# A change to a kernel

A Trainium2 kernel in raw Bass. Each change is traced through the code before it is run; then its result is given, and at the end why.

## The inputs

From the reference program:

~~~python
D_MODEL = 1024
BATCH = 1
SEQ = 256
DEPTH = 2
D_FF = 2816
FFN_HALF = 0.5
DN_HEAD_DIM = 128
DN_HEADS = D_MODEL // 128
DN_WIDTH = DN_HEADS * DN_HEAD_DIM
DN_CONV = 4
DN_CHUNK = 64
SB_HEAD_DIM = 128
SB_HEADS = D_MODEL // 128
SB_WIDTH = SB_HEADS * SB_HEAD_DIM
SB_BLOCK = 128
IN_SIZES = (3 * DN_WIDTH, DN_WIDTH, DN_HEADS, DN_HEADS, SB_WIDTH, SB_WIDTH, SB_WIDTH, D_MODEL, D_MODEL)
N_IN = 4 * DN_WIDTH + 2 * DN_HEADS + 3 * SB_WIDTH + 2 * D_MODEL
RMS_EPS = 1e-6
L2_EPS = 1e-6
GRID_W = 64
Q_BLOCK = 128
ROPE_THETA = 10000.0
EPS = 1e-6
MLA_HEADS = 6
MLA_NOPE = 64
MLA_ROPE = 32
MLA_V = 64
MLA_Q_RANK = 256
MLA_KV_RANK = 128
GQA_HEADS = 6
GQA_KV_HEADS = 2
GQA_DIM = 64
GMLP_GROUPS = 4
GMLP_DIM = 64
GMLP_CHUNK = 128
W_A = MLA_HEADS * MLA_V
W_B = GQA_HEADS * GQA_DIM
W_C = GMLP_GROUPS * GMLP_DIM
D_MIX = W_A + W_B + W_C
IN_SPLITS = (MLA_Q_RANK, MLA_KV_RANK, MLA_ROPE, W_B, GQA_KV_HEADS * GQA_DIM, GQA_KV_HEADS * GQA_DIM, 2 * W_C)
D_IN = 1568
MEM_HEADS = 4
def setup_inputs(seed=0):
    out = dict(first_inputs(seed))
    for name, value in second_inputs(seed + 1).items():
        if name != "x":
            out[name + "_2"] = value
    return out
def setup_inputs(seed=0):
    import zlib
    import numpy as np
    out = dict(_drawn_inputs(seed))
    spreads = {}
    factors = {'mla_q_norm_2': 3.368,
     'gqa_q_norm_2': 4.169,
     'gqa_k_norm_2': 4.681,
     'gmlp_v_norm_2': 3.744,
     'gmlp_b_s_2': 4.189,
     'mem_x_norm_2': 8.0,
     'mem_kv_norm_2': 8.0,
     'ffn_conv_b_2': 8.0}
    for name, (base, spread) in spreads.items():
        noise = np.random.default_rng([zlib.crc32(name.encode()), seed]).standard_normal(out[name].shape)
        drawn = base * np.exp(spread * noise) if base else spread * noise
        out[name] = __import__('jax').numpy.asarray(drawn.astype(out[name].dtype))
    for name, factor in factors.items():
        out[name] = (out[name] * factor).astype(out[name].dtype)
    return out
~~~

## The kernel

This version passes the check below. Parts that the changes do not touch are left out, as marked.

~~~python
from contextlib import ExitStack
from itertools import chain
import numpy as np
import concourse.bass as bass
from concourse import mybir
F32 = mybir.dt.float32
F32R = mybir.dt.float32r
ALU = mybir.AluOpType
ACT = mybir.ActivationFunctionType
AX_X = mybir.AxisListType.X
P = 128
D = 1024
S = 256
ST = S // P
KB = D // P
DFF = 2816
FB = DFF // P
NCH = FB // 2
DEPTH = 2
RING = 3
# ... lines 21 to 30 left out
FFN_UNITS = 3 * NCH
# ... lines 32 to 41 left out
CONSTS = ["ident", "ones", "halves", "tri", "rot", "chunk", "inv0", "inv1", "inv2", "inv3", "inv4", "inv5",
# ... lines 43 to 49 left out
def constants():
# ... lines 51 to 57 left out
    put("halves", (j // 64 == i // 64).astype(np.float32))
# ... lines 59 to 63 left out
    put("chunk", ((j // CHUNK == i // CHUNK) & (j <= i)).astype(np.float32))
# ... lines 65 to 67 left out
    before = (j < i).astype(np.float32)
# ... lines 69 to 99 left out
    def link(self, ins):
        self.n += 1
        ins.then_inc(self.sem, 1)
        self.eng.wait_ge(self.sem, self.n)
# ... lines 104 to 109 left out
DELTA_DVE = Steps(["diff", "lt", "m0"]
                  + sum([[f"m{i + 1}" if i + 1 < LEVELS else "tok"] + ([f"x{i}"] if i + 1 < LEVELS else []) + [f"y{i}"]
                         for i in range(LEVELS)], [])
                  + ["s0", "v1", "s1", "v2", "s2", "v3", "o"])
SB_PE = Steps(["z", "tri", "pv"])
SB_ACT = Steps(["soft", "w", "o"])
SB_DVE = Steps(["nsp", "ex", "o"])
ROWS_ACT = Steps(["ln", "eg"])
ROWS_DVE = Steps(["g", "beg", "cols"])
def scores_order(n):
    return ["s0"] + sum([[f"t{i}"] + ([f"s{i + 1}"] if i + 1 < n else []) + [f"v{i}"] for i in range(n)], [])
M2_BATCHES = 6
M2_SEG_AFTER = 3
M2_PE = Steps(["sums", "wst", "rope", "qrope", "s0", "mix"] + scores_order(M2_BATCHES)[1:])
M2_ACT = Steps(["sq", "gv", "rs", "wst", "gelu", "vrs", "qa", "kv", "e0"]
               + sum([[f"pt{b}"] + ([f"e{b + 1}"] if b + 1 < M2_BATCHES else []) + (["seg2", "seg0"] if b == M2_SEG_AFTER else [])
                      for b in range(M2_BATCHES)], []) + ["seg1"])
M2_DVE = Steps(["gn", "cn", "kpe", "gr", "qr", "vn", "mix", "mx0"]
               + sum([([f"mx{b + 1}"] if b + 1 < M2_BATCHES else []) + [f"o{b}"] for b in range(M2_BATCHES)], []))
ME_BATCHES = 2
ME_ORDER = [f"{kind}{b}" for kind in "stv" for b in range(ME_BATCHES)]
ME_PE = Steps(ME_ORDER)
ME_ACT = Steps([f"{kind}{b}" for kind in ("e", "pt", "oh") for b in range(ME_BATCHES)])
ME_DVE = Steps(["q0", "q1"] + [f"{kind}{b}" for kind in ("mx", "pn", "ol") for b in range(ME_BATCHES)])
TURN_BANKS, ROW_BANK = (2, 3, 4, 5), 6
# ... lines 135 to 141 stand in the diff
FIRST = [("b", 0), ("a", 0), ("sv", 0)] + pair_units(0) + [("sv", 1)]
DELTA_BG = [pair_units(1) + [("sv", 2), ("sv", 3)], pair_units(2) + [("sq", 0), ("sk", 0)],
            pair_units(3) + [("sq", 1), ("sk", 1), ("ga", 0)],
            [("sq", 2), ("sk", 2), ("ga", 1), ("ga", 2), ("gb", 0), ("gb", 1), ("gb", 2)]]
SB_BG = [[("sq", 3), ("sk", 3), ("ga", 3), ("gb", 3), ("gb", 3.5)], [("wa", c) for c in range(4)]]
LAST = [("wb", c) for c in range(4)] + [("wo", c) for c in range(4)]
MIX1_ORDER = FIRST + sum(DELTA_BG, []) + sum(SB_BG, []) + LAST
MIX1_UNITS = len(MIX1_ORDER)
BANK_UNITS = ((MIX1_UNITS + 1) // 2, MIX1_UNITS // 2)
PARTS = 4
WARM = 20
PIECES = 4
DELTA_WEIGHT = [2, 3, 2] + [1] * 10 + [1.3, 1, 1, 1, 1, 1, 1, 1.5, 2]
SB_WEIGHT = [4, 3, 0]
def plan(units, weights):
    parts = [(u, i) for u in units for i in range(PARTS)]
    ends = [round(len(parts) * sum(weights[:i + 1]) / sum(weights)) for i in range(len(weights))]
    return [parts[a:b] for a, b in zip([0] + ends, ends)]
numbers = lambda units: [MIX1_ORDER.index(u) for u in units]
DELTA_PLAN = sum((plan(numbers(units), DELTA_WEIGHT) for units in DELTA_BG), [])
SB_PLAN = plan(numbers(SB_BG[0]), SB_WEIGHT) + plan(numbers(SB_BG[1]), 3 * SB_WEIGHT)
MEM_PLAN = plan(range(9, 13), [4] + [{"s": 1.5, "t": 0.3, "v": 1.5}[step[0]] for step in scores_order(M2_BATCHES)])
LAYER1_TURNS = (2 * FFN_UNITS + MIX1_UNITS) // RING
def mix1_unit(r):
    kind, c = MIX1_ORDER[r]
# ... lines 167 to 176 left out
def build_program(nc, a, const, out):
    ctx = ExitStack()
    with ctx:
# ... lines 180 to 183 left out
        ps = ctx.enter_context(nc.psum_tensor("ps", [P, 8, 512], F32))
# ... lines 185 to 188 left out
        hT_both = sb("hT", [P, 2, KB, S], F32R)
# ... lines 190 to 223 left out
        act_parts, last_act = ([o[:, i:i + 2, :].rearrange("p a n -> p (a n)") for o in (o_h, o_l)] for i in (0, 2))
# ... lines 225 to 238 left out
        def halves(bank):
            return ps[:, bank:bank + 2, 0:S]
        def in_one(bank):
            return ps[:, bank, :].rearrange("p (k n) -> p k n", n=S)
# ... lines 243 to 251 left out
        hi_ready, lo_ready, unit_done = sem("hi_ready"), sem("lo_ready"), sem("unit_done")
# ... lines 253 to 257 left out
        half_done, memory_half, gate_scaled = sem("half_done"), sem("memory_half"), sem("gate_scaled")
        sil_ready, gate_used, up_used, act_ready = (sem(n) for n in ("sil_ready", "gate_used", "up_used", "act_ready"))
# ... lines 260 to 270 left out
        act_own, dve_own = sem("act_own"), sem("dve_own")
# ... lines 272 to 286 left out
        def _(sp):
            def load(b, k, src, kk, n):
# ... lines 289 to 291 left out
                dst = raw[:, slot, 0:kk * n].rearrange("p (k n) -> p k n", k=kk)
                sp.dma_start(dst, src).then_inc(raw_loaded[slot], 16)
            def load_heads(b, k, src):
# ... lines 295 to 297 left out
                dst = raw[:, slot, 0:4 * 384].rearrange("p (k j h e) -> p k j h e", k=4, j=3, h=2)
                src = src.rearrange("o (k p) (h j e) -> p (o k) h j e", p=P, h=2, j=3)
                for h in range(2):
                    for j in range(3):
                        done = heads_loaded[k % 2] if h + j else raw_loaded[slot]
                        sp.dma_start(dst[:, :, j, h, :], src[:, :, h, j, :]).then_inc(done, 16)
# ... lines 304 to 307 left out
            def ffn(w_in, w_out, l, b, between=None):
                gate = lambda k, c, bb=0: load(b + bb, k, cols(w_in, l, 256 * c, 256), 8, 256)
                up = lambda k, c, bb=0: load(b + bb, k, cols(w_in, l, DFF + 256 * c, 256), 8, 256)
                down = lambda k, c, bb=0: load(b + bb, k, rows(w_out, l, 256 * c, 256), 2, D)
                gate(0, 0), up(1, 0), gate(2, 1), up(3, 1), down(4, 0)
                if between is not None:
                    between()
                with sp.Fori(1, NCH - 1) as j:
                    gate(2, j + 1, j), up(3, j + 1, j), down(4, j, j)
                down(2, NCH - 1, NCH - 1)
# ... lines 318 to 326 left out
            for l in range(DEPTH):
                b = LAYER1_TURNS * l
                ffn("ffn1_w_in", "ffn1_w_out", l, b, rest_of_constants if l == 0 else None)
                for r in range(MIX1_UNITS):
                    kind, _, c0, n = mix1_unit(r)
                    w = {"wa": "w_branch_a", "wb": "w_branch_b", "wo": "w_out"}.get(kind, "w_in")
                    load(b + NCH, r, cols(w, l, c0, n), 8, n)
                ffn("ffn2_w_in", "ffn2_w_out", l, b + (FFN_UNITS + MIX1_UNITS) // RING, next_vectors if l + 1 < DEPTH else None)
            with sp.Fori(0, DEPTH) as l:
# ... lines 336 to 352 left out
                for j in range(3):
                    dst = stage[44 * (j % 2):44 * (j % 2) + 44, 1 + j // 2, :]
                    sp.dma_start(dst, taps[j]).then_inc(vec_loaded, 16)
# ... lines 356 to 371 left out
                ffn("ffn_w_up_2", "ffn_w_down_2", l, b + MIX2_UNITS // RING)
# ... lines 373 to 394 left out
        def _(pe):
            pe.sem_inc(unit_done, RING)
# ... lines 397 to 403 left out
            def product(dst, pairs, first=True, last=True):
                n = 0
                for (ah, al), (bh, bl) in pairs:
                    for s, m in ((ah, bh), (al, bh), (ah, bl)):
                        ins = mm(dst, s, m, start=first and n == 0, stop=last and n == 3 * len(pairs) - 1)
                        n += 1
                return ins
            def feature_major(b, k, src, bank, q=None):
                arrived(b, k)
                wh, wl = weights(k, KB, 256)
                for i in range(2):
                    for c in range(KB):
                        if q is not None and i == 0 and c % 2 == 0:
                            pe.wait_ge(h_ready, 4 * q + (c // 2 + 1))
                        ins = product(ps[:, bank, i * S:(i + 1) * S],
                                      [((wh[:, c, i * P:(i + 1) * P], wl[:, c, i * P:(i + 1) * P]), (src[0][:, c, :], src[1][:, c, :]))],
                                      c == 0, c == KB - 1)
                return ins
            def token_major(b, k, src, dst, n=256, kk=8, c0=0, w=256):
                arrived(b, k)
                wh, wl = weights(k, kk, n)
                for t in range(ST):
                    tt = slice(t * P, (t + 1) * P)
                    ins = product(dst(t), [((src[0][:, c, tt], src[1][:, c, tt]), (wh[:, c, c0:c0 + w], wl[:, c, c0:c0 + w])) for c in range(kk)])
# ... lines 428 to 438 left out
            hT, oT = (hT_h, hT_l), (o_h, o_l)
# ... lines 440 to 459 left out
            def feature_part(b, k, bank, q, k0, k1, landed=True):
# ... lines 461 to 464 left out
                    for c in range(k0, k1):
                        if i == 0 and c % 2 == 0:
                            pe.wait_ge(h_ready, 4 * q + (c // 2 + 1))
                        for n, (wt, src) in enumerate(((wh, hT_h), (wl, hT_h), (wh, hT_l))):
                            ins = mm(ps[:, bank, i * S:(i + 1) * S], wt[:, c, i * P:(i + 1) * P], src[:, c, :],
                                     start=(i, c, n) == (0, 0, 0), stop=(c, n) == (KB - 1, 2), skip_group_check=True)
                if k1 == KB:
                    ins.then_inc(unit_done, 1)
            def turn_row(e, bank):
                pe.wait_ge(diag_ready, e + 1)
                ins = mm(ps[:, bank, 0:S], cc("ones"), diag, start=True, stop=True)
                ins.then_inc(row_turned, 1)
            def enter(e, n, q, b, units, banks, row_bank, early, landed=True):
                (u0, bank0), (u1, bank1) = units
                split_at = 2 * early
                feature_part(b, u0, bank0, q, 0, split_at, landed)
                if early < 4:
                    pe.wait_ge(x_ready, updates(n))
                    for g in range(early, 4):
                        turn(g, banks[g])
                    feature_part(b, u1, bank1, q, 0, split_at)
                    turn_row(e, row_bank)
                    feature_part(b, u0, bank0, q, split_at, KB)
                    feature_part(b, u1, bank1, q, split_at, KB)
# ... lines 489 to 495 stand in the diff
                def down(bb, k, first, last):
                    arrived(bb, k)
                    wh, wl = weights(k, 2, D)
                    act_h, act_l = last_act if last else act_parts
                    for at, (n, t) in enumerate(PIECE_ORDER):
                        if last and at == 3 and next_n is not None:
                            pe.wait_ge(x_ready, 4 * next_n + 2)
                            for g in range(2):
                                turn(g, AFTER_FFN_BANKS[g])
                        pairs = []
                        for i in range(2):
                            c = slice(i * S + t * P, i * S + (t + 1) * P)
                            e = slice(n * 512, (n + 1) * 512)
                            pairs.append(((act_h[:, c], act_l[:, c]), (wh[:, i, e], wl[:, i, e])))
                        ins = product(ps[:, 4 + 2 * t + n, :], pairs, first, last)
                        if last and at < 3:
# ... lines 512 to 526 stand in the diff
                pe.wait_ge(vec_loaded, loads)
                for i in range(tiles):
                    ins = nc.tensor.transpose(ps[:, bank, i * P:(i + 1) * P], stage[:, i, :], ident)
                ins.then_inc(vec_taken, 1)
            def quarters(b, r, src, bank, n=256, by_token=False, q=None):
                arrived(b, r)
                w = weights(r, KB, n)
                work = []
                for i in range(ST if by_token else n // P):
                    blk = slice(i * P, (i + 1) * P)
                    for k in range(KB):
                        if by_token:
                            pair = tuple(v[:, k, blk] for v in src), tuple(v[:, k, :] for v in w)
                        else:
                            pair = tuple(v[:, k, blk] for v in w), tuple(v[:, k, :] for v in src)
                        work.append((ps[:, bank, i * S:(i + 1) * S], pair, k))
                for part in range(PARTS):
                    for dst, pair, k in work[len(work) * part // PARTS:len(work) * (part + 1) // PARTS]:
                        if q is not None and k % 2 == 0:
                            pe.wait_ge(h_ready, 4 * q + (k // 2 + 1))
                        ins = product(dst, [pair], k == 0, k == KB - 1)
                    if part == PARTS - 1:
                        ins.then_inc(unit_done, 1)
                    yield
            def unit1_parts(l, b, r, q=None):
# ... lines 552 to 557 left out
                return quarters(b, r, oT if kind in ("wa", "wo") else hT, bank, n, kind in ("wo", "sv"), q)
            def merged_first(l, b, r, bank):
# ... lines 560 to 570 left out
                ins.then_inc(unit_done, 1)
# ... lines 572 to 580 left out
            def delta(l, c):
# ... lines 582 to 666 left out
                for p, (i, t) in enumerate(probs):
                    dst = ps[:, 6 + i, t * P:(t + 1) * P]
                    mm(dst, of(u_v, p), of(attn, p), start=True, stop=False)
# ... lines 670 to 714 left out
            def with_units(steps, todo, parts):
                unit = None
                for at, _ in enumerate(steps):
                    for r, part in todo[at] if at < len(todo) else ():
                        if part == 0:
                            unit = parts(r)
# ... lines 721 to 744 left out
            for l in range(DEPTH):
# ... lines 746 to 756 left out
                ffn(2 * l, b, sil_ready, 2 * NCH * l)
                transposes(3 * l + 1, l)
                mixer1(l, b + NCH, 3 * l + 1)
# ... lines 760 to 762 left out
                ffn(2 * l + 1, b2, sil_ready, 2 * NCH * l + NCH, 3 * l + 3 if l + 1 < DEPTH else None)
# ... lines 764 to 770 left out
            def mixer2(l, b, q):
# ... lines 772 to 774 left out
                feature_major(b, 0, hT, 0, q).then_inc(unit_done, 1)
# ... lines 776 to 779 left out
                product(ps[0:96, 1, S:2 * S], [(col(w, c, 64, 96), hb(c)) for c in range(KB)]).then_inc(unit_done, 1)
                pe.wait_ge(h_ready, 4 * q + 8)
                for u in (2, 3):
# ... lines 783 to 789 left out
                    ins.then_inc(unit_done, 1)
# ... lines 791 to 797 left out
                ins.then_inc(unit_done, 1)
                gmlp = lambda u: token_major(b, u, hT, lambda t: ps[:, u + 1, t * S:(t + 1) * S]).then_inc(unit_done, 1)
# ... lines 800 to 805 left out
                mm(ps[:, 2, :], cc("halves"), flat(kT[:, 3:5, :]), start=True, stop=True)
                mm(ps[:, 3, :], cc("halves"), flat(kT[:, 5:7, :]), start=True, stop=True).then_inc(m2_pe, 1)
# ... lines 808 to 822 left out
                ins.then_inc(unit_done, 1)
# ... lines 824 to 833 left out
                ins.then_inc(unit_done, 1)
# ... lines 835 to 839 left out
                def attention():
                    yield
                    for step in scores_order(M2_BATCHES):
# ... lines 843 to 866 left out
                        else:
                            wa(f"pt{beta}")
                            buf = (qT[:, 4:8, :], zT[:, 0:4, :])[beta % 2]
                            for i in range(2):
                                for t in range(ST):
                                    dst = ps[:, bank, (i * ST + t) * 64:(i * ST + t + 1) * 64]
                                    for kt in range(ST):
# ... lines 874 to 878 left out
                                        ins = mm(dst, buf[:, i * ST + kt, t * P:(t + 1) * P], val, start=kt == 0, stop=kt == ST - 1)
# ... lines 880 to 898 left out
            def memory(l, b, q):
# ... lines 900 to 927 left out
                        ins.then_inc(me_pe, 1)
                wv(f"ol{ME_BATCHES - 1}")
                for m in range(2):
                    arrived(b, 19 + m)
                    wh, wl = weights(19 + m, 4, 512)
                    for t in range(ST):
                        if (m, t) == (1, 1):
                            pe.wait_ge(x_ready, 4 * (n + 1) + 2)
                            for g in range(2):
                                turn(g, TURN_BANKS[g])
                        tt_ = slice(t * P, (t + 1) * P)
                        ins = product(ps[:, 4 + 2 * m + t, :], [((o_h[:, c, tt_], o_l[:, c, tt_]), (wh[:, c, :], wl[:, c, :])) for c in range(4)])
                        if (m, t) == (1, 0):
                            ins.then_inc(memory_half, 1)
                    ins.then_inc(unit_done, 1)
            with pe.Fori(0, DEPTH) as l:
                b = LAYER2_TURNS * l + DEPTH * LAYER1_TURNS
                q = 5 * l + 3 * DEPTH
                n = 3 * l + 3 * DEPTH
                pe.wait_ge(x_ready, updates(n))
                columns(16 * V2_LOADS * l + 16 * (V1_LOADS * DEPTH + V2_LOADS), 3, 7)
                transposes(q, 3 * l + DEPTH)
                transposes(q + 1, 3 * l + (DEPTH + 1), memx, 4)
                mixer2(l, b, q)
# ... lines 952 to 958 stand in the diff
            fn = nc.scalar.activation
            LOGS = "natural_log_exp_and_others"
            def split(b, k, width=UNIT):
                slot = k % RING
                act.wait_ge(raw_loaded[slot], 16 * b + 16 * (k // RING + 1))
                act.wait_ge(unit_done, RING * b + (k + 1))
                fn(hi[:, slot, 0:width], raw[:, slot, 0:width], ACT.Copy).then_inc(hi_ready, 1)
            def mix_split(b, r):
                split(b, r, mix1_width(r))
            def rsqrt(dst, src, scale, to=None):
                own.link(fn(dst, src, ACT.Ln, bias=eps_t[:, 0:1], scale=scale))
                return fn(dst, dst, ACT.Exp, scale=-0.5)
            def stats(src, n, junk=junk):
                for t in range(ST):
                    act.wait_ge(x_ready, 4 * n + (3 + t))
                    own.link(fn(junk[:, t, :], src[:, t, :], ACT.Square, accum_out=ss[:, t:t + 1]))
                    rsqrt(rstd[:, t:t + 1], ss[:, t:t + 1], 1.0 / D).then_inc(rstd_ready, 1)
            def high_pair(q, g, gain, dst, bank):
                act.wait_ge(tr_ready, 4 * q + (g + 1))
                for i in range(2):
                    k = 2 * g + i
                    ins = fn(dst[:, k, :], ps[:, bank, i * S:(i + 1) * S], ACT.Copy, scale=gain(k))
                ins.then_inc(hh_ready, 1)
            def high(q, gain, dst, bank=0):
                for g in range(4):
                    high_pair(q, g, gain, dst, bank + g)
            def squares(n):
                act.wait_ge(x_ready, updates(n))
                for t in range(ST):
                    ins = fn(junk[:, t, :], x[:, t, :], ACT.Square, accum_out=ss[:, t:t + 1])
                own.link(ins)
            def diagonal():
                own.link(rsqrt(rstd[:, 0:ST], ss[:, 0:ST], 1.0 / D))
                for t in range(ST):
                    ins = fn(diag[:, t * P:(t + 1) * P], ident, ACT.Copy, scale=rstd[:, t:t + 1])
                ins.then_inc(diag_ready, 1)
            def take_row(e, bank):
                act.wait_ge(row_turned, e + 1)
# ... lines 997 to 1006 stand in the diff
                F0 = NCH * f
                def silu(j, src=halves(GATE_PAIR)):
                    act.wait_ge(gate_scaled, F0 + j + 1)
                    fn(sil.rearrange("p (k n) -> p k n", n=S), src, ACT.Silu).then_inc(sil_ready, 1)
                silu(0, in_one(bank_of_first))
                split(b, 4)
                split(b, 5)
                silu(1)
                split(b, 6)
                with act.Fori(1, NCH - 2) as j:
                    split(b + j, 4)
                    split(b + j, 5)
                    silu(j + 1)
                    split(b + j, 6)
                split(b + (NCH - 2), 4)
                split(b + (NCH - 2), 5)
                silu(NCH - 1)
            def evac1(l, r):
                kind, c, _, n = mix1_unit(r)
                bank = r % 2
                v = ps[:, bank, 0:2 * n].rearrange("p (k n) -> p k n", n=S)
                arena = {"z": zT, "sq": qT, "sk": kT, "ga": zT, "gb": vT}
                if kind == "sv":
                    dst = tok[:, :, S * c:S * (c + 1)]
                elif kind in arena:
                    dst = arena[kind][:, int(2 * c):int(2 * c) + n // P, :]
                else:
                    return
                act.wait_ge(unit_done, RING * b_of(l) + (r + RING + 1))
                fn(dst, v, ACT.Copy).then_inc(bank_free[bank], 1)
            def b_of(l):
                return LAYER1_TURNS * l + NCH
# ... lines 1039 to 1091 left out
            def stick(l, c):
# ... lines 1093 to 1107 left out
                if c == 1:
                    for chunk in (3, 3.5):
                        freed(l, MIX1_ORDER.index(("gb", chunk)))
# ... lines 1111 to 1120 left out
                if c == 0:
                    act.wait_ge(unit_done, RING * b_of(l) + (MIX1_ORDER.index(("gb", 3.5)) + RING + 1))
# ... lines 1123 to 1147 left out
            def mixer1(l, b):
                mix_split(b, 2)
                act.wait_ge(unit_done, RING * b + (0 + RING + 1))
# ... lines 1151 to 1171 left out
            def first_high(gain):
                for g in range(4):
                    c = slice(g * UNIT // 4, (g + 1) * UNIT // 4)
                    if g == 0:
                        act.wait_ge(raw_loaded[0], 16)
                        act.wait_ge(unit_done, 1)
# ... lines 1178 to 1182 left out
            for l in range(DEPTH):
# ... lines 1184 to 1203 left out
                ffn(2 * l, b)
                act.preload_act_table_set(LOGS)
                mix_split(b + NCH, 0)
                mix_split(b + NCH, 1)
                stats(x, 3 * l + 1)
                high(3 * l + 1, gain1(V1_MIX), hT_h)
                mixer1(l, b + NCH)
# ... lines 1211 to 1217 left out
                ffn(2 * l + 1, b2, AFTER_MIX_GATE)
            def done(b, r):
                act.wait_ge(unit_done, RING * b + (r + RING + 1))
# ... lines 1221 to 1223 left out
            def mixer2(l, b):
# ... lines 1225 to 1278 left out
                def mem_out(r):
                    m = (r - 9) % 2
                    done(b, r)
                    dst = mem_k[:, 2 * m:2 * m + 2, :] if r < 11 else mem_v[:, :, S * m:S * (m + 1)]
                    fn(dst, two(ps[:, 7 - m, :]), ACT.Copy).then_inc(mem_kv, 1)
# ... lines 1284 to 1309 left out
                        for i in range(2 * ST):
                            ins = fn(pbuf[:, i * S:(i + 1) * S], ps[:, 2 * w + i // ST, (i % ST) * S:(i % ST + 1) * S], ACT.Exp,
                                     bias=negmax[:, w, i:i + 1], scale=scale(beta), accum_out=psum_p[:, w, i:i + 1])
                        sig(ins)
                    elif kind == "t":
                        wp(step)
                        sig(fn(pts[w], ps[:, bank[w]:bank[w] + 2, :].rearrange("p b (k n) -> p (b k) n", n=S), ACT.Copy))
                    else:
                        after(beta)
                    yield
            def memory(l, b, n, q):
                wp = lambda name: act.wait_ge(me_pe, ME_PE.at(l, name))
                wv = lambda name: act.wait_ge(me_dve, ME_DVE.at(l, name))
                sig = lambda ins: ins.then_inc(me_act, 1)
                two = lambda v: v.rearrange("p (k n) -> p k n", n=S)
                two_next(b, 15)
                high_pair(q + 3, 0, gain2(V2_MEMX), hT_h, MEMORY_BANKS[0])
                two_next(b, 16)
                for g in range(1, 3):
                    high_pair(q + 3, g, gain2(V2_MEMX), hT_h, MEMORY_BANKS[g])
                enter(2 * l + 2 * DEPTH, n, q + 3, gain2(V2_MEMX), MEMORY_BANKS, MEMORY_ROW, 3, lambda i: split(b, 19 + i))
                def out_high(beta):
                    wp(f"v{beta}")
                    sig(fn(o_h[:, 2 * beta:2 * beta + 2, :], two(ps[:, 2 * beta, :]), ACT.Copy))
                for _ in attention(ME_ORDER, wp, wv, sig, lambda n: P ** -0.5, (kT[:, 4:8, :], zT[:, 0:4, :]), (4, 6), out_high):
# ... lines 1335 to 1357 stand in the diff
                own.restart()
                b = LAYER2_TURNS * l + DEPTH * LAYER1_TURNS
                n, q = 3 * l + 3 * DEPTH, 5 * l + 3 * DEPTH
                act.preload_act_table_set(LOGS)
                act.wait_ge(mem_loaded, 16 * l + 16)
                for t in range(ST):
                    own.link(fn((sqf, rsf)[t], memx[:, t, :], ACT.Square, accum_out=ss[:, 6 + t:7 + t]))
                    rsqrt(rstd[:, 6 + t:7 + t], ss[:, 6 + t:7 + t], 1.0 / D).then_inc(mem_rstd, 1)
                split(b, 0)
                split(b, 1, MIX2_WIDTHS[1])
                stats(x, n)
                act.wait_ge(vec_ready, l + (DEPTH + 1))
                high(q, gain2(V2_MIX), hT_h)
                high(q + 1, gain2(V2_MEMKV), o_h, 4)
                mixer2(l, b)
                high(q + 2, gain2(V2_ON), o_h)
                for r in range(13, 15):
                    two_next(b, r)
                memory(l, b, n + 1, q)
                bf = b + MIX2_UNITS // RING
                split(bf, 0)
                split(bf, 1)
                for g in range(2):
                    high_pair(q + 4, g, gain2(V2_FFN), hT_h, TURN_BANKS[g])
                enter(2 * l + (2 * DEPTH + 1), n + 2, q + 4, gain2(V2_FFN), TURN_BANKS, ROW_BANK, 2, lambda i: split(bf, 2 + i))
                conv_ffn(l, bf)
            stats(x, 6 * DEPTH)
        @block.vector
        def _(dve):
# ... lines 1387 to 1403 left out
            def by_row(v):
                return tt(v, v, over(row[:], 2), ALU.mult)
            def joined(bank):
                high, low = halves(bank), ps[:, bank:bank + 2, S:2 * S]
                t = yinv[:].rearrange("p (k n) -> p k n", n=S)
                tt(t, low, over(row[:], 2), ALU.mult)
                own.link(by_row(high))
                return tt(high, high, t, ALU.add)
            def halve(h, l_, src):
                own.link(V.tensor_copy(h, src))
                return tt(l_, src, h.bitcast(F32), ALU.subtract)
            def columns(n, dst, tiles, bank=7):
                dve.wait_ge(vec_taken, n + 1)
                V.tensor_copy(dst, ps[:, bank, 0:tiles * P]).then_inc(vec_ready, 1)
            def add_ffn(f, b, scale, lows=None):
                for at, (n, t) in enumerate(PIECE_ORDER):
                    if at < 3:
                        dve.wait_ge(half_done, 3 * f + (at + 1))
                    else:
                        dve.wait_ge(unit_done, RING * b + (FFN_UNITS + RING))
                    c = slice(512 * n, 512 * (n + 1))
                    stt(out=x[:, t, c], in0=ps[:, 4 + 2 * t + n, :], scalar=scale, in1=x[:, t, c],
                        op0=ALU.mult, op1=ALU.add).then_inc(x_ready, 1)
                    if lows is not None and at >= 2:
                        lows(at - 2)
                if lows is not None:
                    lows(2)
# ... lines 1431 to 1444 stand in the diff
                        dve.wait_ge(unit_done, RING * bb + (kd + RING + 1))
# ... lines 1446 to 1453 stand in the diff
                own.restart()
                chunk(b + (NCH - 2), 2, 3, None, NCH - 1, last_act)
                add_ffn(f, b, 0.5, lows)
            def freed(l, r):
                dve.wait_ge(bank_free[r % 2], BANK_UNITS[r % 2] * l + (r // 2 + 1))
            def evac1(l, b, r, blocks=(0, 1)):
                kind, c, _, n = mix1_unit(r)
                bank = r % 2
                sl = slice(int(2 * c), int(2 * c) + 2)
                if kind in ("z", "sq", "sk", "sv", "ga", "gb", "b"):
                    return
                dve.wait_ge(unit_done, RING * b + (r + RING + 1))
                src = ps[:, bank, :].rearrange("p (k n) -> p k n", n=S)
                if kind in ("q", "k", "v"):
                    dst = {"q": qT, "k": kT, "v": vT}[kind]
                    w = lambda j, i: vec1[:, V1_CONV + 24 * j + 8 * "qkv".index(kind) + 2 * c + i:][:, 0:1]
                    for i in blocks:
                        ins = ts(dst[:, 2 * c + i, :], src[:, i, :], w(3, i), None, ALU.mult)
                    own.link(ins)
                    for j in (2, 1, 0):
                        d = 3 - j
                        for i in blocks:
                            o = dst[:, 2 * c + i, d:S]
                            ins = stt(out=o, in0=src[:, i, 0:S - d], scalar=w(j, i), in1=o, op0=ALU.mult, op1=ALU.add)
                        if j:
# ... lines 1479 to 1506 left out
            def delta(l, c):
# ... lines 1508 to 1524 left out
                own.link(tt(four(decay[:]), four(decay[:]), over(cc("chunk"), 4), ALU.mult))
# ... lines 1526 to 1612 left out
            def mixer1(l, b):
# ... lines 1614 to 1616 left out
                dve.wait_ge(unit_done, RING * b + (1 + RING + 1))
# ... lines 1618 to 1652 left out
            dve.sem_inc(act_ready, 1)
# ... lines 1654 to 1656 left out
            for l in range(DEPTH):
# ... lines 1658 to 1671 left out
                ffn(2 * l, b, 2 * l)
# ... lines 1673 to 1675 left out
                mixer1(l, b + NCH)
# ... lines 1677 to 1683 left out
                ffn(2 * l + 1, b2, 2 * l + 1, AFTER_MIX_GATE, lows)
                dve.wait_ge(x_ready, updates(3 * l + 3))
            def mixer2(l, b, q):
# ... lines 1687 to 1698 left out
                dve.wait_ge(unit_done, RING * b + (6 + RING + 1))
# ... lines 1700 to 1757 left out
                for m in range(4):
                    dve.wait_ge(unit_done, RING * b + (13 + m + RING + 1))
# ... lines 1760 to 1769 left out
            def memory(l, b, n, q):
# ... lines 1771 to 1775 left out
                for m in range(2):
                    dve.wait_ge(unit_done, RING * b + (17 + m + RING + 1))
# ... lines 1778 to 1792 left out
                for at, (m, t) in enumerate(PIECE_ORDER):
                    if at == 2:
                        dve.wait_ge(memory_half, l + 1)
                    else:
                        dve.wait_ge(unit_done, RING * b + (19 + m + RING + 1))
                    c = slice(512 * m, 512 * (m + 1))
                    tt(x[:, t, c], x[:, t, c], ps[:, 4 + 2 * m + t, :], ALU.add).then_inc(x_ready, 1)
                    if at >= 2:
                        low_pair(q + 4, at - 2, gain2(V2_FFN), hT_h, hT_l, TURN_BANKS[at - 2])
                for g in range(2, 4):
                    low_pair(q + 4, g, gain2(V2_FFN), hT_h, hT_l, TURN_BANKS[g])
            def conv_ffn(l, b):
                F0, G0 = NCH * l + 2 * NCH * DEPTH, NCH * l
                def convolve(dst, src, blk):
                    for i in range(2):
                        c0 = i * S
                        ins = ts(dst[:, c0:c0 + S], src[:, i, :], vcol(V2_TAP[1], blk, i), vcol(V2_CB, blk, i), ALU.mult, ALU.add)
                    own.link(ins)
                    for i in range(2):
                        c0 = i * S
                        o = dst[:, c0 + 1:c0 + S]
                        ins = stt(out=o, in0=src[:, i, 0:S - 1], scalar=vcol(V2_TAP[0], blk, i), in1=o, op0=ALU.mult, op1=ALU.add)
                    own.link(ins)
                    for i in range(2):
                        c0 = i * S
                        o = dst[:, c0:c0 + S - 1]
                        ins = stt(out=o, in0=src[:, i, 1:S], scalar=vcol(V2_TAP[2], blk, i), in1=o, op0=ALU.mult, op1=ALU.add)
# ... lines 1820 to 1834 stand in the diff
                    if kd is not None:
                        dve.wait_ge(unit_done, RING * bb + (kd + RING + 1))
# ... lines 1837 to 1849 stand in the diff
            with dve.Fori(0, DEPTH) as l:
                own.restart()
                b = LAYER2_TURNS * l + DEPTH * LAYER1_TURNS
                n, q = 3 * l + 3 * DEPTH, 5 * l + 3 * DEPTH
                columns(l + DEPTH, vec2[:, :], 3)
                scaled(x, l + DEPTH)
                for t in range(ST):
                    dve.wait_ge(mem_rstd, ST * l + (t + 1))
                    ts(memx[:, t, :], memx[:, t, :], rstd[:, 6 + t:7 + t], None, ALU.mult).then_inc(xn_ready, 1)
                dve.wait_ge(vec_ready, l + (DEPTH + 1))
                low(q, gain2(V2_MIX), hT_h, hT_l)
                low(q + 1, gain2(V2_MEMKV), o_h, o_l, 4)
                mixer2(l, b, q)
                memory(l, b, n + 1, q)
                conv_ffn(l, b + MIX2_UNITS // RING)
                dve.wait_ge(x_ready, updates(3 * l + (3 * DEPTH + 3)))
            dve.wait_ge(start_loaded, 32)
            for t in range(ST):
                dve.wait_ge(rstd_ready, ST * (2 * DEPTH) + (t + 1))
                stt(out=result[:, t, :], in0=x[:, t, :], scalar=rstd[:, t:t + 1], in1=gain_row, op0=ALU.mult, op1=ALU.mult).then_inc(out_ready, 1)
def kernel(**inputs):
    import numpy as _np
    import concourse.bacc as _bacc
    from concourse import mybir as _mybir
    from concourse.bass_utils import run_bass_kernel_spmd as _run
# ... lines 1875 to 1886 left out
~~~

## The check

Each version is built for the chip and then run in the instruction-level simulator with its race detector on. The run must end, and the outputs must be finite and agree with the reference within bounds. A version can fail by a data race, a semaphore race, a deadlock, NaN or inf, wrong values, a read of memory that it has not written, or a refusal by the build. The simulator fills memory that was never written with NaN and refuses most reads of bytes that still belong to an earlier tile.

## Change 1, to the kernel above

~~~diff
--- before.py
+++ after.py
@@ -135,7 +135,8 @@
 AFTER_FFN_BANKS, AFTER_FFN_ROW = (2, 3, 4, 6), 5
 MEMORY_BANKS, MEMORY_ROW = (0, 1, 2, 3), 4
 AFTER_MIX_GATE = 7
-GATE_PAIR, UP_PAIR = 2, 0
+GATE_PAIR, UP_PAIR, SECOND_UP = 2, 0, 0
+FIRST_SILU, SECOND_SILU = 7, 1
 PIECE_ORDER = [(n, t) for n in range(2) for t in range(ST)]
 def pair_units(c):
     return [(kind, c) for kind in ("q", "k", "v", "z")]
@@ -489,7 +490,7 @@
                 else:
                     turn_row(e, row_bank)
                     feature_part(b, u1, bank1, q, 0, KB)
-            def ffn(f, b, gate_read, G0, next_n=None):
+            def ffn(f, b, gate_read, G0, next_n=None, last_up=None):
                 F0 = NCH * f
                 def up(bb, k, bank):
                     wide(bb, k, bank).then_inc(unit_done, 1)
@@ -512,15 +513,22 @@
                             ins.then_inc(half_done, 1)
                     ins.then_inc(unit_done, 1)
                 up(b, 2, GATE_PAIR)
+                pe.wait_ge(gate_read, G0 + 1)
+                feature_major(b, 3, hT, SECOND_UP).then_inc(unit_done, 1)
                 pe.wait_ge(act_ready, F0 + 2)
-                up(b, 3, UP_PAIR)
                 down(b, 4, True, False)
-                with pe.Fori(1, NCH - 1) as j:
+                def turn_of(j, last_up=None):
                     pe.wait_ge(gate_read, G0 + j + 1)
                     up(b + j, 2, GATE_PAIR)
                     pe.wait_ge(act_ready, F0 + j + 2)
-                    up(b + j, 3, UP_PAIR)
+                    if last_up is None:
+                        up(b + j, 3, UP_PAIR)
+                    else:
+                        feature_major(b + j, 3, hT, last_up).then_inc(unit_done, 1)
                     down(b + j, 4, False, False)
+                with pe.Fori(1, NCH - 2) as j:
+                    turn_of(j)
+                turn_of(NCH - 2, last_up)
                 pe.wait_ge(act_ready, F0 + NCH + 1)
                 down(b + (NCH - 1), 2, False, True)
             def columns(loads, tiles, bank):
@@ -952,7 +960,7 @@
                 memory(l, b, q)
                 bf = b + MIX2_UNITS // RING
                 enter(2 * l + (2 * DEPTH + 1), n + 2, q + 4, bf, ((0, 0), (1, 1)), TURN_BANKS, ROW_BANK, 2)
-                ffn(l + 2 * DEPTH, bf, gate_used, NCH * l)
+                ffn(l + 2 * DEPTH, bf, gate_used, NCH * l, last_up=UP_PAIR)
         @block.scalar
         def _(act):
             own = Own(act, act_own)
@@ -997,10 +1005,10 @@
                 fn(row[:], ps[:, bank, 0:S], ACT.Copy).then_inc(row_ready, 1)
             def enter(e, n, q, gain, banks, row_bank, early, next_split):
                 squares(n)
+                next_split(0)
                 for g in range(early, 4):
                     high_pair(q, g, gain, hT_h, banks[g])
                 diagonal()
-                next_split(0)
                 take_row(e, row_bank)
                 next_split(1)
             def ffn(f, b, bank_of_first=0):
@@ -1335,23 +1343,24 @@
                     pass
             def conv_ffn(l, b):
                 F0, G0 = NCH * l + 2 * NCH * DEPTH, NCH * l
-                def silu(j, dst=ps[:, UP_PAIR:UP_PAIR + 2, S:2 * S]):
+                def silu(j, dst):
                     act.wait_ge(gate_used, G0 + j + 1)
-                    act.wait_ge(up_used, G0 + j + 1)
+                    act.wait_ge(act_ready, F0 + j + 1)
                     fn(dst, decay[:].rearrange("p (k n) -> p k n", n=S), ACT.Silu).then_inc(sil_ready, 1)
-                silu(0, in_one(0))
+                silu(0, in_one(FIRST_SILU))
                 split(b, 4)
                 split(b, 5)
-                silu(1)
+                silu(1, in_one(SECOND_SILU))
                 split(b, 6)
                 with act.Fori(1, NCH - 2) as j:
                     split(b + j, 4)
                     split(b + j, 5)
-                    silu(j + 1)
                     split(b + j, 6)
+                    act.wait_ge(up_used, G0 + j + 2)
+                    silu(j + 1, ps[:, UP_PAIR:UP_PAIR + 2, S:2 * S])
                 split(b + (NCH - 2), 4)
                 split(b + (NCH - 2), 5)
-                silu(NCH - 1)
+                silu(NCH - 1, halves(GATE_PAIR))
             def gain2(at):
                 return lambda k: vec2[:, at + k:at + k + 1]
             with act.Fori(0, DEPTH) as l:
@@ -1431,14 +1440,14 @@
                     lows(3)
             def ffn(f, b, e, bank_of_first=0, lows=None):
                 F0 = NCH * f
-                def chunk(bb, kg, ku, kd, j, parts=act_parts, first=None):
-                    gate, up = first or (halves(GATE_PAIR), halves(UP_PAIR))
+                def chunk(bb, kg, ku, kd, j, parts=act_parts, one_gate=None, one_up=None):
+                    gate, up = one_gate or halves(GATE_PAIR), one_up or halves(UP_PAIR)
                     dve.wait_ge(unit_done, RING * bb + (kg + RING + 1))
-                    (by_row(gate) if first else joined(GATE_PAIR)).then_inc(gate_scaled, 1)
+                    (by_row(gate) if one_gate else joined(GATE_PAIR)).then_inc(gate_scaled, 1)
                     dve.wait_ge(gate_scaled, F0 + j + 1)
                     dve.wait_ge(act_ready, F0 + j + 1)
                     dve.wait_ge(unit_done, RING * bb + (ku + RING + 1))
-                    own.link(by_row(up) if first else joined(UP_PAIR))
+                    own.link(by_row(up) if one_up else joined(UP_PAIR))
                     dve.wait_ge(sil_ready, F0 + j + 1)
                     own.link(tt(up, sil.rearrange("p (k n) -> p k n", n=S), up, ALU.mult))
                     if kd is not None:
@@ -1446,8 +1455,8 @@
                     h, l_ = (v.rearrange("p (k n) -> p k n", n=S) for v in parts)
                     halve(h, l_, up).then_inc(act_ready, 1)
                 dve.wait_ge(row_ready, e + 1)
-                chunk(b, 0, 1, None, 0, first=(in_one(bank_of_first), in_one(1)))
-                chunk(b, 2, 3, 4, 1)
+                chunk(b, 0, 1, None, 0, one_gate=in_one(bank_of_first), one_up=in_one(1))
+                chunk(b, 2, 3, 4, 1, one_up=in_one(SECOND_UP))
                 with dve.Fori(1, NCH - 2) as j:
                     own.restart()
                     chunk(b + j, 2, 3, 4, j + 1)
@@ -1820,15 +1829,15 @@
                     return ins
                 def vcol(at, blk, i):
                     return vec2[:, bass.ds(blk + (at + i), 1)]
-                def chunk(bb, kg, ku, kd, j, parts=act_parts, first=None):
-                    gate, up, silu = first or (halves(GATE_PAIR), halves(UP_PAIR), ps[:, UP_PAIR:UP_PAIR + 2, S:2 * S])
+                def chunk(bb, kg, ku, kd, j, parts=act_parts, one_gate=None, one_up=None, silu=ps[:, UP_PAIR:UP_PAIR + 2, S:2 * S]):
+                    gate, up = one_gate or halves(GATE_PAIR), one_up or halves(UP_PAIR)
                     dve.wait_ge(unit_done, RING * bb + (kg + RING + 1))
                     dve.wait_ge(sil_ready, F0 + j)
                     dve.wait_ge(act_ready, F0 + j + 1)
-                    own.link(by_row(gate) if first else joined(GATE_PAIR))
+                    own.link(by_row(gate) if one_gate else joined(GATE_PAIR))
                     convolve(decay, gate, 2 * j).then_inc(gate_used, 1)
                     dve.wait_ge(unit_done, RING * bb + (ku + RING + 1))
-                    own.link(by_row(up) if first else joined(UP_PAIR))
+                    own.link(by_row(up) if one_up else joined(UP_PAIR))
                     convolve(mlev, up, 2 * j + FB).then_inc(up_used, 1)
                     dve.wait_ge(sil_ready, F0 + j + 1)
                     own.link(tt(up, silu, mlev.rearrange("p (k n) -> p k n", n=S), ALU.mult))
@@ -1837,13 +1846,13 @@
                     h, l_ = (v.rearrange("p (k n) -> p k n", n=S) for v in parts)
                     halve(h, l_, up).then_inc(act_ready, 1)
                 dve.wait_ge(row_ready, 2 * l + (2 * DEPTH + 2))
-                chunk(b, 0, 1, None, 0, first=(in_one(0), in_one(1), in_one(0)))
-                chunk(b, 2, 3, 4, 1)
+                chunk(b, 0, 1, None, 0, one_gate=in_one(0), one_up=in_one(1), silu=in_one(FIRST_SILU))
+                chunk(b, 2, 3, 4, 1, one_up=in_one(SECOND_UP), silu=in_one(SECOND_SILU))
                 with dve.Fori(1, NCH - 2) as j:
                     own.restart()
                     chunk(b + j, 2, 3, 4, j + 1)
                 own.restart()
-                chunk(b + (NCH - 2), 2, 3, None, NCH - 1, last_act)
+                chunk(b + (NCH - 2), 2, 3, None, NCH - 1, last_act, one_up=in_one(UP_PAIR), silu=halves(GATE_PAIR))
                 add_ffn(l + 2 * DEPTH, b, 1.0)
             def gain2(at):
                 return lambda k: vec2[:, at + k:at + k + 1]
~~~

### Trace

1. The diff, hunk by hunk.
 - Constants: `SECOND_UP` = 0, `FIRST_SILU` = 7, `SECOND_SILU` = 1.
 - PE `ffn`: chunk 1's up product becomes one bank (bank 0), behind `gate_read` instead of `act_ready`. The loop is cut to j = 1..8 with trip 9 unrolled and an optional one-bank `last_up`.
 - PE call in layer 2: `last_up=UP_PAIR`, bank 0.
 - ACT `enter`: `next_split(0)` moves ahead of `high_pair` and `diagonal`.
 - ACT `conv_ffn`: silu destinations become bank 7, bank 1, columns S:2S of banks 0-1, and finally banks 2-3. Waits on `act_ready` and `up_used` change, and `split(b + j, 6)` goes before the silu.
 - DVE `ffn` and `conv_ffn`: `first` splits into `one_gate`, `one_up` and `silu`.

2. Unit counts. NCH = 11. PE turn j computes gate j+1 (unit 2), up j+1 (unit 3) and down j (unit 4). The old `Fori(1, NCH - 1)` ran j = 1..9. The new one runs 1..8, then `turn_of(NCH - 2, last_up)` runs 9. The final `down(b + (NCH - 1), 2, False, True)` stays, so `unit_done` gets the same increments in the same order.

3. Chunk 1's up product, shared `ffn`. Can bank 0 still be live?
 - In FFN1 of the unrolled layers the chunk 0 gate is in bank 0. DVE runs `by_row(gate)` and increments `gate_scaled`; ACT `silu(0)` waits for it, reads bank 0 into `sil`, and increments `sil_ready`. PE waits for `sil_ready` at G0 + 1, so both accesses are over. The rest of chunk 0 uses bank 1.
 - In FFN2 the first gate is in bank 7. `sil_ready` G0 + 1 follows ACT's and DVE's earlier mixer work, and `enter` waits `pe.wait_ge(x_ready, updates(n))`, so bank 0's final evacuation precedes it.
 - In layer 2 `gate_read` is `gate_used`. It is incremented by the last op of `convolve(decay, gate, ...)`, the final reader of gate bank 0. The old silu(0) result lived in that bank; it is now in bank 7. Closed.

4. Is the value right? `feature_major` puts wh·hh, wl·hh and wh·hl into one region, where `wide` plus `joined` added the high and low halves. DVE now reads `in_one(SECOND_UP)`, columns 0:512 of bank 0, exactly what `feature_major` writes, and applies `by_row` once. The i = 1 group's start clears the bank's bits, but group i = 0 is complete by then. The Trainium skill's PSUM page says clearing touches bits, not data. Correct.

5. Next PE writes. Turn 1 writes gate 2 to banks 2-3 after `gate_read` G0 + 2, then up 2 to banks 0-1 after `act_ready` F0 + 3. `act_ready` starts at 1, so F0 + 3 means chunks 0 and 1 are finished. Chunk 1's up (bank 0) and its layer 2 silu (bank 1) are then dead.

6. Layer 2 silu(0) in bank 7. Does it meet a down accumulator? `ps[:, 4 + 2 * t + n, :]` with t = n = 1 is bank 7. `down(b, 4, True, False)` waits for F0 + 2, which chunk 0's `halve` gives after the linked `tt(up, silu, ...)` has read bank 7. Earlier, bank 7 held the memory output piece; DVE adds it into x, and ACT's `squares(n)` waits for `x_ready` at `updates(n)`. Both sides close.

7. silu(1) in bank 1. Chunk 0's up is there until its `halve`. The new wait with j = 1 is `act_ready` F0 + 2, which is that `halve`. Meanwhile PE writes bank 0, and DVE works on banks 2-3 and then bank 0. No shared bank.

8. silu(2) in the ACT loop, j = 1: waits `up_used` G0 + 3, `gate_used` G0 + 3, `act_ready` F0 + 3. The third `up_used` comes after chunk 2's up has been joined and convolved into `mlev`, so columns S:2S of banks 0-1 are free, and DVE next touches the up banks only after `sil_ready` F0 + 3. A middle trip, j = 5, gives silu(6) with `up_used` G0 + 7 and `act_ready` F0 + 7: the same relation. The j = 8 trip gives silu(9), read by DVE's last loop chunk 9 through the default `silu`.

9. silu(10) in `halves(GATE_PAIR)`. It waits for `gate_used` G0 + 11, after chunk 10's gate is read, and `act_ready` F0 + 11. No later gate is issued in this FFN, and layer 2 has `next_n=None`, so the early turn into banks 2-3 does not occur. PE trip 9 writes the last up to bank 0 only, after F0 + 11, when chunk 9's silu is consumed. DVE uses `one_up=in_one(UP_PAIR)` and `silu=halves(GATE_PAIR)`, which match. The next trip of l enters behind `x_ready`.

10. Does `split(b + j, 6)` before silu(j+1) make a cycle? It needs `unit_done` RING·(b+j) + 7, which is unit 3 of turn j. That unit needs weights split as number 6 one turn earlier, and `act_ready` F0 + j + 2, which is chunk j. Chunk j needs silu(j), already issued. For j = 1: silu(1) precedes the loop, chunk 1 completes once down 0 is done, and PE produces up 2. silu(2) is needed only by chunk 2's product. No cycle. silu(10) follows splits 4 and 5 of turn 9; split 5 needs unit 2 of that turn, which needs `gate_used` of chunk 9, already independent of silu(10).

11. The moved `next_split(0)`. For the conv FFN it is split 2, needing `unit_done` RING·bf + 3, the end of memory unit 20. `squares(n)` has already waited for all x updates, which need that unit. For `memory` it is split 19, needing unit 16; DVE adds units 13..16 into x before the same wait. Could the raw load depend on `high_pair` or `diagonal`? For the FFN, `gate(2, 1)` follows `up(1, 0)` directly in the SP stream, and `between` comes later. The SP lines for unit 19 and the arguments of layer 1's `enter` calls are left out. Nothing printed makes a raw load wait on diagonal or row work. `diag`, `ss` and `hi` are disjoint, so the move spoils no data.

12. Operands. `tt(up, silu, mlev)` has one PSUM input and one SBUF input. ACT writes fp32 to PSUM, and all views are [P, 2, 256]. `sil_ready`, `gate_used`, `up_used` and `act_ready` still get one increment per chunk. Fewer `own.link` calls in DVE chunk 1 are counted by `self.n`, and `own.restart()` stands at the head of each loop body. The truth test `one_gate or halves(...)` now falls on an access pattern instead of a tuple; an ordinary object or one with length 128 is true, though its class is not printed.

13. Weighing. Every bank reuse has a completed reader behind a semaphore, and no wait cycle appears. The riskiest new access is silu(0) in bank 7, a down accumulator bank; PE's `pe.wait_ge(act_ready, F0 + 2)` before `down(b, 4, True, False)` closes it. The residual doubt is in unprinted SP lines. The forecast is a pass.

Verdict before the run: it passes the check (chance of passing: 85 in 100).

### Result

The version failed with a data race.

~~~text
RaceCondition: Single-core race (core 0)
READ(sb_levels) without proper synchronization with prior op WRITE(sb_levels) which is DVE instruction #1322, but this READ is only synchronized with DVE instructions through #1321.
Prior Instruction I-17400 : DVE TensorScalarPtr wait:S[dve_own]>=28 out=[dt.float32@sb_levels_set+1024:[[2048, 128], [1, 255]]] in=[dt.float32@ps_set+513:[[4096, 128], [1, 255]], dt.float32@sb_vec2_set+278:[[384, 128], [1, 1]], dt.float32@sb_levels_set+1024:[[2048, 128], [1, 255]]] op0=AluOpType.mult reverse0=False op1=AluOpType.add reverse1=False apply_transpose=False is_tensor_scalar_addr=False is_scalar_tensor_tensor=True is_tensor_tensor_scan=False negate_second_output=False 
Current Instruction I-17403 : DVE TensorTensor wait:S[sil_ready]>=R[DVE_tmp_17376] out=[dt.float32@ps_set+512:[[4096, 128], [1, 512]]] in=[dt.float32@ps_set+3584:[[4096, 128], [1, 512]], dt.float32@sb_levels_set+1024:[[2048, 128], [1, 512]]] op=AluOpType.mult  update:S[dve_own]++1
~~~

## Trying a fix

The message names two DVE instructions. I-17400 is the last tap of `convolve(mlev, up, ...)`, writing from bank 1 at ps+513. I-17403, `tt(up, silu, mlev...)`, reads that buffer with silu at ps+3584, bank 7, so this is chunk 0. Its only wait is `sil_ready`. `convolve` links only its first two passes; the last one increments `up_used`. Before the change every silu waited for `up_used` G0 + j + 1, so `sil_ready` carried that write's completion back to DVE. The change replaced that wait by `act_ready` in `silu`; only the loop's calls regain it, so chunks 0, 1 and 10 lack the order. The repair must order DVE's product after its own convolution. One DVE wait serves all three and leaves the early silus free.

~~~diff
--- before.py
+++ after.py
@@ -1840,4 +1840,5 @@
                     own.link(by_row(up) if one_up else joined(UP_PAIR))
                     convolve(mlev, up, 2 * j + FB).then_inc(up_used, 1)
+                    dve.wait_ge(up_used, G0 + j + 1)
                     dve.wait_ge(sil_ready, F0 + j + 1)
                     own.link(tt(up, silu, mlev.rearrange("p (k n) -> p k n", n=S), ALU.mult))
~~~

The wait counts exactly the increment of chunk j's last tap, so `mlev` is complete before the product reads it, in every chunk. The increment is on DVE itself and precedes the wait, so no cycle arises; `gate_scaled` is already waited on that way. Later `up_used` increments follow this wait in DVE order, and ACT's loop wait is still followed by `sil_ready` before the next one. Remaining risk: a hidden fault in later chunks of layer 2. Chance of passing: 88 in 100.

The patched version passed the check.

The patched version passes, which confirms that the missing DVE wait caused the reported race; it was not run on a chip. The patch cures the fault: the counted increment sits on the last instruction of `convolve`. The early silu destinations and the relaxed ACT waits stay. In chunks 2 to 9 the new wait repeats order that `sil_ready` already carries through ACT's `up_used` wait. No other printed place needs the same mend.

## Why change 1 failed

The rule behind the message: a DVE read of bytes that an earlier DVE instruction wrote needs a completion wait or an explicit drain between the two. Before the change ACT's wait on `up_used`, followed by `sil_ready`, gave that order in every chunk.

On a chip the effect is unclear: the Trainium skill's VectorE page measures stale tails between consecutive DVE ops without a semaphore, but this reader reaches the last columns late in its stream.

The trace in hindsight. No step followed the removed wait. Step 1 recorded that the waits on `act_ready` and `up_used` change. Steps 6, 7 and 9 then asked whether each silu destination bank was free. Step 9 listed what silu(10) waits for, `gate_used` and `act_ready`, without asking what the dropped `up_used` had also ordered. Step 12 checked `tt(up, silu, mlev)` for operand memories and counted links, but not who had completed the write of `mlev`; `.then_inc(up_used, 1)` alone makes DVE wait for nothing.

Listing the waits between the last `stt` of `convolve` and the `tt` would have shown `sil_ready` alone, and walking back from `silu(0, in_one(FIRST_SILU))` would have met `gate_used` and `act_ready`, neither of which follows that write for the same chunk. Step 13's claim that every bank reuse is closed left out this SBUF read-after-write. Its forecast of a pass was false, and so was its weighing: the riskiest new access was the product's read of `mlev`, not silu(0) in bank 7, and the fault stood in printed ACT and DVE lines, not in the unprinted SP lines. The `up_used` values in step 8 recount correctly, but they protect chunks 2 to 9 only.

To carry over. When a change drops or swaps a wait on another engine, list every same-engine write and read that the old round trip ordered, not only the buffer whose reuse the wait seemed to guard.
